# A change to a kernel

A Trainium2 kernel in raw Bass. Each change is traced through the code before it is run; then its result is given, and at the end why.

## The inputs

From the reference program:

~~~python
D_MODEL = 1024
BATCH = 1
SEQ = 1024
DEPTH = 2
CTX_LEN = 256
GRID_W = 64
NORM_EPS = 1e-6
N_MOD = 6
MIX_WIDTH = D_MODEL
SC_WIDTH = MIX_WIDTH // 2
SC_CONV = 3
SC_PAD_LEFT = 1
GLA_HEADS = 4
GLA_VALUE = MIX_WIDTH // 2
GLA_DV = GLA_VALUE // GLA_HEADS
GLA_DK = GLA_DV // 2
GLA_KEY = GLA_HEADS * GLA_DK
GLA_RANK = 16
GLA_TAU = 16.0
GLA_CHUNK = 64
EVEN_SIZES = (SC_WIDTH, SC_WIDTH, SC_WIDTH, GLA_KEY, GLA_VALUE)
EVEN_KV_SIZES = (GLA_KEY, GLA_VALUE, GLA_RANK, GLA_RANK)
EVEN_KV_START = 3 * SC_WIDTH + GLA_KEY + GLA_VALUE
EVEN_IN = EVEN_KV_START + GLA_KEY + GLA_VALUE + 2 * GLA_RANK
EVEN_OUT = SC_WIDTH + GLA_VALUE
LRU_WIDTH = MIX_WIDTH // 2
LRU_HEADS = 4
LRU_HEAD_DIM = LRU_WIDTH // LRU_HEADS
LRU_CONV = 4
LRU_PAD_LEFT = 2
LRU_C = 8.0
SG_WIDTH = MIX_WIDTH // 2
SG_GROUPS = 4
SG_GROUP_DIM = SG_WIDTH // SG_GROUPS
SG_CHUNK = 128
ODD_SIZES = (LRU_WIDTH, LRU_WIDTH, SG_WIDTH, SG_WIDTH)
ODD_IN = 2 * LRU_WIDTH + 2 * SG_WIDTH
N_EXPERTS = 16
~~~

The reference program's inputs, by name, type and shape:

~~~text
x: float32 [1, 1024, 1024]
c: float32 [1, 1024]
ctx: float32 [1, 256, 1024]
c_ctx: float32 [1024]
ada_w: float32 [2, 1024, 6144]
ada_b: float32 [2, 6144]
norm_mix_g: float32 [2, 1024]
norm_ffn_g: float32 [2, 1024]
norm_final_g: float32 [1024]
ev_w_in: float32 [1, 1024, 3104]
ev_conv_w: float32 [1, 3, 512]
ev_conv_b: float32 [1, 512]
ev_decay_up: float32 [1, 2, 16, 256]
ev_decay_b: float32 [1, 2, 256]
ev_norm_g: float32 [1, 512]
ev_w_out: float32 [1, 1024, 1024]
od_w_in: float32 [1, 1024, 2048]
od_conv_w: float32 [1, 4, 512]
od_conv_b: float32 [1, 512]
od_gate_a_w: float32 [1, 2, 4, 128, 128]
od_gate_a_b: float32 [1, 2, 512]
od_gate_x_w: float32 [1, 2, 4, 128, 128]
od_gate_x_b: float32 [1, 2, 512]
od_lambda: float32 [1, 2, 512]
od_sg_norm_g: float32 [1, 512]
od_sg_w: float32 [1, 4, 128, 128]
od_sg_b: float32 [1, 4, 128]
od_w_out: float32 [1, 1024, 1024]
moe_router: float32 [2, 1024, 16]
moe_w_gate: float32 [2, 16, 1024, 1024]
moe_w_up: float32 [2, 16, 1024, 1024]
moe_w_down: float32 [2, 16, 1024, 1024]
~~~

## The kernel

This version passes the check below. Parts that the changes do not touch are left out, as marked.

~~~python
from contextlib import ExitStack
import concourse.bass as bass
from concourse import mybir
F32 = mybir.dt.float32
F32R = mybir.dt.float32r
U32 = mybir.dt.uint32
ALU = mybir.AluOpType
ACT = mybir.ActivationFunctionType
AXX = mybir.AxisListType.X
P = 128
D = 1024
KC = D // P
TL = 8
TC = 2
NT = TL + TC
T = NT * P
LAT = TL * P
CTX = TC * P
BANK = 512
# ... lines 20 to 28 left out
NE = 16
# ... lines 30 to 33 left out
PIECE = 1024
E_BG, E_CG, E_XA, E_Q, E_G, E_K, E_V, E_LR = 0, 512, 1024, 1536, 1792, 2304, 2560, 3072
O_XB, O_GB, O_U, O_V = 0, 512, 1024, 1536
VEC = {}
# ... lines 38 to 41 left out
    VEC[_name] = _row
    _row += _n
NVEC = _row
def build(nc, I, out):
    ctx = ExitStack()
    with ctx:
# ... lines 48 to 57 left out
        vcol = sb("vcol", P)
# ... lines 59 to 71 left out
        gbS = bc[:, :].rearrange("p (c t) -> p c t", c=4)
# ... lines 73 to 75 left out
        router = sb("router", KC * NE)
# ... lines 77 to 80 left out
        vmv = sb("vmv", 2 * TL)
        vsd = sb("vsd", 2 * TL)
# ... lines 83 to 86 left out
        R_H, R_Hr = sb_twice("R_H", KC * T)
        R_C, R_Cr = sb_twice("R_C", KC * T)
        R_M, R_Mr = sb_twice("R_M", 15360)
        R_W, R_Wr = sb_twice("R_W", 11264)
        def tokens_of(region, k, c0, cn):
            if c0 < LAT:
                return region[:, LAT * k + c0:LAT * k + c0 + cn]
            return region[:, KC * LAT + CTX * k + c0 - LAT:KC * LAT + CTX * k + c0 - LAT + cn]
# ... lines 95 to 103 left out
        whigh = [R_Wr[:, a:a + PIECE] for a in high_at]
        wlow = [R_Wr[:, a:a + PIECE] for a in raw_at]
# ... lines 106 to 109 left out
        cat = R_C[:, :].rearrange("p (k t) -> p k t", k=KC)
# ... lines 111 to 115 left out
        TMP = [R_W[:, 6144 + T * i:6144 + T * (i + 1)] for i in range(4)]
        wout = R_W[:, 0:8192].rearrange("p (k n) -> p k n", k=KC)
        XB = [R_W[:, 8192 + D * i:8192 + D * (i + 1)] for i in range(2)]
        XN = R_W[:, 10240:11264]
# ... lines 120 to 126 stand in the diff
        attS = R_H[:, 7680:9728].rearrange("p (b r n) -> p b r n", b=2, r=2)
        TST = R_H[:, 9728:10240].rearrange("p (r b e) -> p r b e", r=2, b=2)
        SQ = [R_W[:, 8192 + 512 * i:8192 + 512 * (i + 1)] for i in range(2)]
        RS = [R_W[:, 9216 + 512 * i:9216 + 512 * (i + 1)] for i in range(2)]
        XC = R_M[:, 0:5120].rearrange("p (c t) -> p c t", c=4)
        HL = R_M[:, 5120:9216].rearrange("p (c t) -> p c t", c=4)
# ... lines 133 to 140 stand in the diff
        affT = R_M[:, 14336:14336 + LAT // 2]
        raw = [R_M[:, UNIT * s:UNIT * (s + 1)] for s in range(7)] + [R_H[:, 0:UNIT]]
        wlo = [R_Hr[:, UNIT * s:UNIT * (s + 1)] for s in range(1, 5)]
# ... lines 144 to 163 left out
        ps = ctx.enter_context(nc.psum_tensor("ps", [P, 8, BANK], F32))
        def wide(s, n):
            return ps[:, 3 * s:3 * s + 3, :].rearrange("p b n -> p (b n)")[:, 0:n]
# ... lines 167 to 181 left out
        even_units = [("lr", E_LR + 2 * RANK - P, 0), ("k0", E_K, 1), ("k1", E_K + P, 2), ("v3", E_V + 3 * P, 3),
                      ("v0", E_V, 0), ("v1", E_V + P, 1), ("v2", E_V + 2 * P, 2)]
        even_late = [(n, h + i, c + (h + i) * P) for h in (0, 2) for n, c in (("cg", E_CG), ("xa", E_XA), ("bg", E_BG)) for i in range(2)]
# ... lines 185 to 193 stand in the diff
        slot_of = [s for _, _, s in units]
        n_in_slot = [slot_of[:i + 1].count(slot_of[i]) + (len(range(slot_of[i], N_LATE, WS)) if i >= n_even else 0)
                     for i in range(len(units))]
        previous = [max([j for j in range(i) if slot_of[j] == slot_of[i]], default=None) for i in range(len(units))]
# ... lines 198 to 201 left out
        def gap_ada(i, part):
            group, place = i // 6, 2 * (i % 6) + part
            if place < KC:
# ... lines 205 to 219 stand in the diff
        for j in jobs:
            for e in emptied:
                emptied[e].append(emptied[e][-1] + (j[3] == e))
        job_at = {j[:2] + (i >= n_even_jobs,): i for i, j in enumerate(jobs)}
# ... lines 224 to 231 left out
        weight_low_done = sem("weight_low_done")
        h_high_done = sem("h_high_done")
        h_low_done = sem("h_low_done")
# ... lines 235 to 252 left out
        vector_own = sem("vector_own")
# ... lines 254 to 260 left out
        h_written_by_vector = sem("h_written_by_vector")
        h_written_by_scalar = sem("h_written_by_scalar")
        job_done = sem("job_done")
        job_emptied_by_scalar = sem("job_emptied_by_scalar")
# ... lines 265 to 286 left out
        mixed_high_done = sem("mixed_high_done")
        mixed_low_done = sem("mixed_low_done")
# ... lines 289 to 294 left out
        recurrent_part_done = sem("recurrent_part_done")
        spatial_gate_applied = sem("spatial_gate_applied")
        lru_item_done = sem("lru_item_done")
# ... lines 298 to 330 left out
        odd_weights_loaded = sem("odd_weights_loaded")
# ... lines 332 to 335 left out
        v_normed = sem("v_normed")
        v_statistics_done = sem("v_statistics_done")
        v_deviation_done = sem("v_deviation_done")
        spatial_mixed = sem("spatial_mixed")
# ... lines 340 to 348 left out
        logits_done = sem("logits_done")
# ... lines 350 to 357 left out
        class Chain:
            def __init__(self, eng, s):
                self.eng, self.s, self.n = eng, s, 0
            def mark(self, ins):
                self.n += 1
                ins.then_inc(self.s, 1)
                return self.n
            def do(self, ins):
                self.eng.wait_ge(self.s, self.mark(ins))
# ... lines 367 to 388 left out
        for i, (name, _, _) in enumerate(units):
            if name in ("v0", "v1", "v2", "v3"):
                used_when.append((v_tile_done, NT if name in ("v0", "v1") else 2 * NT))
            elif name in ("w0", "w1", "w2", "w3"):
                used_when.append((v_tile_done, 2 * NT + (TL if name in ("w0", "w1") else 2 * TL)))
            else:
                kind = ("lr", 0) if name == "lr" else (name[:-1], int(name[-1]))
                used_when.append((job_done, job_at[kind + (i >= n_even,)] + 1))
        SPLIT = [(0, BANK), (BANK, BANK), (2 * BANK, T - 2 * BANK)]
# ... lines 398 to 442 left out
        def act_late_ada(act):
            act.wait_ge(projected, NT)
            for a in LATE:
# ... lines 446 to 450 left out
                nc.scalar.copy(late_cols[a - 4], ps[:, 7 - 2 * (a - 4), :]).then_inc(late_columns_copied, 1)
# ... lines 452 to 460 left out
        def banks_free(pe, j):
            if j >= 2:
                if emptied["act"][j - 1]:
# ... lines 464 to 470 stand in the diff
            wh = whigh[slot_of[u]].rearrange("p (k n) -> p k n", k=KC)
            wl = wlow[slot_of[u]].rearrange("p (k n) -> p k n", k=KC)
            for part, (c0, cn) in enumerate(SPLIT):
                if c0 >= n:
# ... lines 475 to 482 stand in the diff
                if part < 2 and beside is not None:
                    what, at = gap_ada(beside, part)
                    if what == "unit":
                        if at == N_FIRST:
                            pe.wait_ge(v_tile_copied, 2 * NT)
                        ada(pe, at)
# ... lines 489 to 494 stand in the diff
            for k in range(KC):
                xh, xl = tokens_of(R_Hr, k, t * P, P), tokens_of(R_Cr, k, t * P, P)
# ... lines 497 to 510 left out
            ada_rows(pe, 0)
# ... lines 512 to 519 stand in the diff
                banks_free(pe, j)
                for c0, cn in SPLIT:
                    ins = pe.matmul(wide(j % 2, T)[:, c0:c0 + cn], decup[96:128, pd * P:(pd + 1) * P],
                                    lrT[96:128, c0:c0 + cn], start=True, stop=True)
                ins.then_inc(job_done, 1)
# ... lines 525 to 527 left out
            for x in range(2 * NT):
                half, t = divmod(x, NT)
                if t == 0:
                    pe.wait_ge(weight_low_done, max(index["v0"], index["v1"]) + 1 if half == 0 else index["v2"] + 1)
# ... lines 532 to 539 left out
        def pe_gla(pe):
            pe.wait_ge(constants_made, N_CONST)
            for p in range(2):
                pe.wait_ge(keys_decayed, p + 1)
                for g in range(5):
                    n = 5 * p + g
                    if p == 0 and g == 0:
                        pe.wait_ge(job_emptied_by_scalar, emptied["act"][n_even_jobs])
                        pe.wait_ge(job_emptied_by_vector, emptied["dve"][n_even_jobs])
# ... lines 549 to 630 left out
        def pe_wout(pe, l):
            nt = NT if l == 0 else TL
            n0 = norm0["ffn0"] if l == 0 else norm0["ffn1"]
            r0 = 0 if l == 0 else NT
            if l == 1:
                pe.wait_ge(job_emptied_by_scalar, emptied["act"][len(jobs)])
# ... lines 637 to 639 left out
            pe.wait_ge(wout_loaded[1], 16 * (l + 1))
            if l == 0:
# ... lines 642 to 648 stand in the diff
                        pe.wait_ge(residual_added, r0 + i - 1)
                    pe.wait_ge(mixed_high_done, r0 + i + 1)
                    pe.wait_ge(mixed_low_done, r0 + i + 1)
# ... lines 652 to 664 left out
                if 2 <= i <= nt + 1:
# ... lines 666 to 669 left out
                        pe.wait_ge(lowrank_weights_loaded, 32 + 16 * (l + 1))
# ... lines 671 to 677 stand in the diff
                    t = i - 3
# ... lines 679 to 688 left out
        def act_root(act, n):
            b = n % 2
            act.wait_ge(squares_summed, n + 1)
            nc.scalar.activation(st[:, 4 * b + 1:4 * b + 2], st[:, 4 * b:4 * b + 1], ACT.Sqrt,
                                 bias=epsc[:, 0:1], scale=1.0 / D).then_inc(root_taken, 1)
# ... lines 694 to 698 left out
        def act_blocks(act, n, l, t, bank):
            act.wait_ge(normed_transposed, n + 1)
            if t >= 2:
# ... lines 702 to 708 stand in the diff
            dve.wait_ge(normed_transposed, n + 1)
            if t >= 2:
# ... lines 711 to 717 stand in the diff
        def act_normed_out(act, n, t, bank):
            act.wait_ge(normed_transposed, n + 1)
            nc.scalar.copy(tile_of(R_C, 4, t), ps[:, bank + 1, :].rearrange("p (k t) -> p k t", k=4)).then_inc(
                h_written_by_scalar, 1)
        def dve_normed_out(dve, n, t, bank):
            dve.wait_ge(normed_transposed, n + 1)
            nc.vector.tensor_copy(tile_of(R_C, 0, t), ps[:, bank, :].rearrange("p (k t) -> p k t", k=4)).then_inc(
                h_written_by_vector, 1)
        MODULATED = [(c0, cn, k) for c0, cn in SPLIT for k in range(KC)]
# ... lines 727 to 747 left out
        def dve_h_rest(dve, full, c0, cn, k):
            dve.wait_ge(vector_own, full)
            nc.vector.tensor_tensor(tokens_of(R_Cr, k, c0, cn), tokens_of(R_C, k, c0, cn), tokens_of(R_Hr, k, c0, cn),
                                    ALU.subtract).then_inc(h_low_done, 1)
        def act_weight_high(act, u):
            act.wait_ge(unit_loaded[slot_of[u]], 16 * n_in_slot[u])
            nc.scalar.copy(whigh[slot_of[u]], wraw[slot_of[u]]).then_inc(weight_high_done, 1)
        def dve_weight_low(dve, u):
            dve.wait_ge(weight_high_done, u + 1)
            nc.vector.tensor_tensor(wlow[slot_of[u]], wraw[slot_of[u]], whigh[slot_of[u]],
                                    ALU.subtract).then_inc(weight_low_done, 1)
# ... lines 759 to 774 left out
        def dve_ada_columns(dve, a):
# ... lines 776 to 784 left out
            for w in range(2):
                src = columns_.rearrange("p (j q r) -> p r q j", j=4, q=4)[:, w]
# ... lines 787 to 790 left out
            if g in (0, 2):
                w_, blk, v0 = (0, 8, VEC["mix_g"]) if g == 0 else (1, 32, VEC["ffn_g"])
# ... lines 793 to 800 left out
        def act_even_job(act, own, j):
            kind, b, n, who = jobs[j]
# ... lines 803 to 841 left out
        def dve_even_job(dve, own, j):
            kind, b, n, who = jobs[j]
# ... lines 844 to 854 left out
            w0 = VEC["ev_conv_w"] + b
# ... lines 856 to 995 left out
        def dve_gates(dve, own, l, ne):
            if l == 1:
                dve.wait_ge(job_done, len(jobs))
# ... lines 999 to 1012 left out
            for c in range(4):
# ... lines 1014 to 1016 left out
                nc.vector.tensor_tensor(wlo_out[:, 2 * c:2 * c + 2, :], wout[:, 2 * c:2 * c + 2, :],
                                        whi_out[:, 2 * c:2 * c + 2, :], ALU.subtract).then_inc(wout_low_done, 1)
        def act_weights_high(act, l, c):
            act.wait_ge(wout_loaded[c // 3], 16 * (l + 1))
            if c == 0:
                if l == 0:
                    act.wait_ge(outputs_done, 10)
                else:
# ... lines 1025 to 1047 stand in the diff
                if m < 2:
                    act_weights_high(act, l, m)
                if l == 1:
                    act.wait_ge(recurrent_part_done, 1)
# ... lines 1052 to 1054 left out
        def dve_wout(dve, own, l):
            nt, n0, r0 = (NT, norm0["ffn0"], 0) if l == 0 else (TL, norm0["ffn1"], NT)
            ne = 64 + NE if l == 0 else 32 + NE
            dve_gates(dve, own, l, ne)
            for i in range(nt + 3):
                if i + 1 < nt:
                    dve_tile_low(dve, l, i + 1)
                if i < nt:
# ... lines 1063 to 1068 left out
                    nc.vector.tensor_tensor(XB[n % 2], XB[n % 2], y, ALU.add).then_inc(residual_added, 1)
                if 1 <= i <= nt:
                    dve_blocks(dve, n0 + i - 1, l, i - 1, 0)
                if 2 <= i <= nt + 1:
                    t, b = i - 2, 16 + 4 * (i % 2)
                    dve.wait_ge(logits_done, r0 + t + 1)
# ... lines 1075 to 1084 left out
                if i >= 3:
                    t = i - 3
                    dve.wait_ge(affinities_transposed, r0 + t + 1)
                    part, col = 32 * (t // (TL // 2)), (t % (TL // 2)) * P
# ... lines 1089 to 1117 left out
        def act_wout(act, own, l):
            nt, n0, r0 = (NT, norm0["ffn0"], 0) if l == 0 else (TL, norm0["ffn1"], NT)
# ... lines 1120 to 1144 left out
        def sp_wout(sp, l):
            nt, n0, r0 = (NT, norm0["ffn0"], 0) if l == 0 else (TL, norm0["ffn1"], NT)
            w = (I["ev_w_out"] if l == 0 else I["od_w_out"]).rearrange("l (k p) n -> (l p) k n", p=P)
            if l == 0:
                sp.wait_ge(job_done, n_even_jobs)
# ... lines 1150 to 1153 left out
            else:
                sp.wait_ge(job_done, len(jobs))
                sp.wait_ge(v_tile_done, 2 * NT + 2 * TL)
                sp.dma_start(wout[:, 0:6, :], w[:, 0:6, :]).then_inc(wout_loaded[0], 16)
                sp.wait_ge(lru_item_done, 8)
# ... lines 1159 to 1165 stand in the diff
                    if i >= 2:
                        sp.wait_ge(tile_stored[n % 2], 16 * xst_count[n - 2])
# ... lines 1168 to 1171 left out
                if i >= 1:
                    t, n = i - 1, n0 + i - 1
                    sp.wait_ge(residual_added, r0 + t + 1)
# ... lines 1175 to 1182 stand in the diff
        def act_square(act, n):
            if not before_mixer(n):
# ... lines 1185 to 1220 left out
        def load_first_unit(sp, l, u):
            w = (I["moe_w_gate"], I["moe_w_up"])[u // 4].rearrange("l e (j k p) n -> (l e j) p k n", j=4, p=P)
            sp.dma_start(raw[u].rearrange("p (k n) -> p k n", k=2), w[4 * NE * l + u % 4]).then_inc(raw_slot_loaded[u], 16)
        def sp_moe(sp, l):
# ... lines 1225 to 1227 left out
            def load(m, e, e2, odd):
                u, slot = first_unit(l, m, e, odd)
                for j in range(4):
# ... lines 1231 to 1240 left out
                    src = w[m][(n0 + e) * 4 + j] if isinstance(e, int) else \
# ... lines 1242 to 1250 left out
        def pe_moe(pe, l):
            n0 = NE * l
            C = CAPC if l == 0 else 0
            def unit(m, e, e2, odd, j, lo, hi, bank):
# ... lines 1255 to 1257 left out
                wh, wl = (x[j].rearrange("p (k n) -> p k n", k=2) for x in (whi, wlo))
# ... lines 1259 to 1354 left out
        def act_moe(act, l):
            n0 = NE * l
            C = CAPC if l == 0 else 0
# ... lines 1358 to 1445 left out
        def dve_moe(dve, l):
            n0 = NE * l
            C = CAPC if l == 0 else 0
# ... lines 1449 to 1489 left out
            def step(e2, odd):
# ... lines 1491 to 1532 left out
                if C:
                    src = ps[:, 7, 0:8 * C].rearrange("p (k h t) -> p h k t", k=4, h=2)
# ... lines 1535 to 1569 left out
        def pool_moe(pool, l):
            n0 = NE * l
            C = CAPC if l == 0 else 0
# ... lines 1573 to 1591 left out
            def scatter(count, first):
# ... lines 1593 to 1605 left out
                if C:
# ... lines 1607 to 1609 left out
                    pool.indirect_dma_start(out=xres, out_offset=bass.IndirectOffsetOnAxis(ap=gidx[0:C, 3:4], axis=0),
                                            in_=outc[0:C, :], in_offset=None, compute_op=ALU.add).then_inc(context_rows_scattered, 16)
# ... lines 1612 to 1637 left out
        def act_final(act):
            n0 = norm0["final"]
            act.wait_ge(rows_scattered, 16 * 2 * NE)
            for t in range(TL):
                q = 32 + 4 * t
                act.wait_ge(tile_in_loaded[t], 16 * 3)
                nc.scalar.activation(XN, FB[t], ACT.Square, accum_out=st[:, q:q + 1]).then_inc(squares_summed, 1)
                act.wait_ge(squares_summed, n0 + t + 1)
# ... lines 1646 to 1652 stand in the diff
                own.do(nc.vector.reciprocal(st[:, q + 2:q + 3], st[:, q + 1:q + 2]))
                nc.vector.scalar_tensor_tensor(out=FB[t], in0=FB[t], scalar=st[:, q + 2:q + 3], in1=bc[:, 3 * D:4 * D],
                                               op0=ALU.mult, op1=ALU.mult).then_inc(final_tile_done, 1)
        def pe_odd(pe):
# ... lines 1657 to 1659 left out
            pe.wait_ge(odd_weights_loaded, 64)
# ... lines 1661 to 1667 left out
            for kind, b in odd_order:
                if kind in ("ga", "gx"):
# ... lines 1670 to 1678 left out
                    ins.then_inc(job_done, 1)
                    j += 1
                elif kind == "v":
                    half, t = divmod(b, TL)
                    if t == 0:
                        pe.wait_ge(weight_low_done, index["w1" if half == 0 else "w3"] + 1)
# ... lines 1685 to 1707 stand in the diff
                    tile_in(act, n)
                    act_square(act, n)
                    act_root(act, n)
# ... lines 1711 to 1724 stand in the diff
                    nc.scalar.activation(vln[:, t, 256 * half:256 * half + 256], ps[:, 6 + b % 2, 0:256],
                                         ACT.Gelu_apprx_tanh).then_inc(v_gelu_done, 1)
# ... lines 1727 to 1734 left out
                act.wait_ge(job_done, j + 1)
                w = wide(j % 2, jobs[j][2])
                if kind == "xb":
                    nc.scalar.copy(TMP[b], w).then_inc(job_emptied_by_scalar, 1)
                elif kind in ("gb", "u"):
                    nc.scalar.activation(uS[b] if kind == "u" else gbS[:, b, :], w, ACT.Gelu_apprx_tanh).then_inc(job_emptied_by_scalar, 1)
                else:
                    c, d = b // 2, b % 2
                    x = 1 if kind == "gx" else 0
                    v0 = VEC["gate_x_b" if x else "gate_a_b"] + 4 * d + c
                    if b >= 1:
                        act.wait_ge(lru_item_done, b)
                    else:
                        act.wait_ge(odd_conv_done, 4)
                    nc.scalar.activation(TMP[x], w, ACT.Sigmoid, bias=vcol[:, v0:v0 + 1]).then_inc(job_emptied_by_scalar, 1)
                    if x:
                        m = 4 * d + c
                        act.wait_ge(job_emptied_by_scalar, emptied["act"][j + 1])
# ... lines 1753 to 1755 left out
                        act.wait_ge(lru_square_done, b + 1)
# ... lines 1757 to 1775 stand in the diff
                    for i, (a, z) in groups.items():
                        if b == TL + z - 1:
                            for t in range(a, z):
                                dve.wait_ge(v_gelu_done, TL + t + 1)
                                ins = nc.vector.bn_stats(vst[:, 6 * t:6 * t + 6], vln[:, t, :])
                            own.do(ins)
                            for t in range(a, z):
# ... lines 1783 to 1795 stand in the diff
                    tap = [vcol[:, w0 + 4 * i:w0 + 4 * i + 1] for i in range(4)]
                    own.do(nc.vector.tensor_scalar(XC[:, b, :], TMP[b], tap[2],
                                                   vcol[:, VEC["od_conv_b"] + b:VEC["od_conv_b"] + b + 1],
# ... lines 1799 to 1810 left out
                elif kind == "gx":
                    c, d = b // 2, b % 2
                    dve.wait_ge(job_emptied_by_scalar, emptied["act"][j + 1])
# ... lines 1814 to 1822 left out
                    if d == 0:
                        own.do(nc.vector.tensor_tensor_scan(h[:, LAT:T], TMP[0][:, LAT:T], TMP[1][:, LAT:T], 0.0,
                                                            ALU.mult, ALU.add))
                        nc.vector.tensor_tensor_scan(HL[:, c, :], TMP[0][:, 0:LAT], TMP[1][:, 0:LAT], h[:, T - 1:T],
                                                     ALU.mult, ALU.add).then_inc(lru_item_done, 1)
                    else:
                        rev = slice(None, None, -1)
                        own.do(nc.vector.tensor_tensor_scan(h[:, LAT:T][:, rev], TMP[0][:, LAT:T][:, rev],
                                                            TMP[1][:, LAT:T][:, rev], 0.0, ALU.mult, ALU.add))
                        own.do(nc.vector.tensor_tensor_scan(h[:, 0:LAT][:, rev], TMP[0][:, 0:LAT][:, rev],
# ... lines 1833 to 1861 stand in the diff
            own.do(pool.memset(ident[:, :], 0.0))
            pool.affine_select(out=ident[:, :], in_=ident[:, :], compare_op=ALU.not_equal, fill=1.0, base=0,
# ... lines 1864 to 1887 left out
        def _(sp):
# ... lines 1889 to 1898 left out
            for name, src, rows in small:
                sp.dma_start(vrow[VEC[name]:VEC[name] + rows, :],
                             flat(src).rearrange("(r n) -> r n", n=P)).then_inc(small_vectors_loaded, 16)
            sp.dma_start(adab_row[0:96, :], flat(I["ada_b"]).rearrange("(r n) -> r n", n=P)).then_inc(small_vectors_loaded, 16)
# ... lines 1903 to 1909 left out
            for d in range(2):
                sp.dma_start(decup[96 + RANK * d:96 + RANK * (d + 1), 256 * d:256 * (d + 1)], I["ev_decay_up"][0, d]).then_inc(lowrank_weights_loaded, 16)
# ... lines 1912 to 1930 left out
            for name in ("xb0", "xb1", "xb2"):
                load_unit(index[name])
            sp.wait_ge(rows_scattered, 16 * NE)
            sp.wait_ge(context_rows_scattered, 16 * NE)
# ... lines 1935 to 1941 stand in the diff
                load_unit(u)
# ... lines 1943 to 1956 left out
        def _(act):
# ... lines 1958 to 1962 left out
            for w, name in enumerate(("c", "c_ctx")):
                nc.scalar.activation(s3[:, :, w], vcol[:, VEC[name]:VEC[name] + KC], ACT.Silu).then_inc(cond_silu_done, 1)
# ... lines 1965 to 2077 left out
~~~

## The check

Each version is built for the chip and then run in the instruction-level simulator with its race detector on. The run must end, and the outputs must be finite and agree with the reference within bounds. A version can fail by a data race, a semaphore race, a deadlock, NaN or inf, wrong values, a read of memory that it has not written, or a refusal by the build. The simulator fills memory that was never written with NaN and refuses most reads of bytes that still belong to an earlier tile.

## Change 1, to the kernel above

~~~diff
--- before.py
+++ after.py
@@ -120,7 +120,8 @@
         whi_out = R_Hr[:, 0:8192].rearrange("p (k n) -> p k n", k=KC)
         wlo_out = R_Wr[:, 0:8192].rearrange("p (k n) -> p k n", k=KC)
         cathi = [R_Mr[:, 12288 + D * i:12288 + D * (i + 1)].rearrange("p (k t) -> p k t", k=KC) for i in range(2)]
-        hN = [R_H[:, 8192 + D * i:8192 + D * (i + 1)].rearrange("p (k t) -> p k t", k=KC) for i in range(2)]
+        hN = [[region[:, a + D * i:a + D * (i + 1)].rearrange("p (k t) -> p k t", k=KC) for i in range(2)]
+              for region, a in ((R_H, 8192), (R_M, 10240))]
         diag = [[R_H[:, 8192 + D * i:8192 + D * (i + 1)] for i in range(2)], [R_M[:, D * i:D * (i + 1)] for i in range(2)]]
         ktok = R_H[:, 0:2560].rearrange("p (t r d) -> p t r d", t=NT, r=2)
         SIN = R_H[:, 2560:7680].rearrange("p (r c e) -> p r c e", r=2, c=NCH)
@@ -133,8 +134,8 @@
         vln = R_M[:, 9216:13312].rearrange("p (t n) -> p t n", t=TL)
         sgw = R_M[:, 13312:13824].rearrange("p (g n) -> p g n", g=4)
         sgwT = R_M[:, 13824:14336].rearrange("p (g n) -> p g n", g=4)
-        sgb = R_M[:, 14848:15360].rearrange("p (g n) -> p g n", g=4)
-        cat1 = R_C[:, 0:8192].rearrange("p (k t) -> p k t", k=KC)
+        sgain = R_M[:, 14848:15360]
+        sgb = R_M[:, 14336:14848].rearrange("p (g n) -> p g n", g=4)
         catlo = [R_Cr[:, :].rearrange("p (k t) -> p k t", k=KC), R_Cr[:, 0:8192].rearrange("p (k t) -> p k t", k=KC)]
         gatew = [R_M[:, a:a + 512].rearrange("p (x d j) -> p x d j", x=2, d=2) for a in (14336, 13312)]
         uS = [R_H[:, 8192:9216], R_H[:, 9216:10240], R_C[:, 8192:9216], R_C[:, 9216:10240]]
@@ -185,9 +186,9 @@
         even_late += [("g", i, E_G + i * P) for i in range(4)] + [("q", i, E_Q + i * P) for i in range(2)]
         even_units += [(f"{n}{b}", col, i % 3) for i, (n, b, col) in enumerate(even_late)]
         odd_units = [("xb0", O_XB, 0), ("xb1", O_XB + P, 1), ("xb2", O_XB + 2 * P, 2), ("xb3", O_XB + 3 * P, 0),
-                     ("w0", O_V, 1), ("w1", O_V + P, 2), ("gb0", O_GB, 0), ("w2", O_V + 2 * P, 1), ("w3", O_V + 3 * P, 2),
-                     ("gb1", O_GB + P, 0), ("gb2", O_GB + 2 * P, 1), ("gb3", O_GB + 3 * P, 2),
-                     ("u0", O_U, 0), ("u1", O_U + P, 1), ("u2", O_U + 2 * P, 2), ("u3", O_U + 3 * P, 0)]
+                     ("w0", O_V, 1), ("w1", O_V + P, 2), ("gb0", O_GB, 0), ("gb1", O_GB + P, 0), ("gb2", O_GB + 2 * P, 0),
+                     ("gb3", O_GB + 3 * P, 0), ("w2", O_V + 2 * P, 1), ("w3", O_V + 3 * P, 2),
+                     ("u0", O_U, 0), ("u1", O_U + P, 0), ("u2", O_U + 2 * P, 1), ("u3", O_U + 3 * P, 2)]
         n_even = len(even_units)
         units = even_units + odd_units
         index = {name: i for i, (name, _, _) in enumerate(units)}
@@ -205,15 +206,15 @@
                 return "unit", N_FIRST + KC * group + place
             return ("rows", 1 + group) if place == 9 else (None, None)
         odd_order = [("xb", c) for c in range(4)]
-        fill = [[("v", i) for i in range(6)], [("v", 6), ("v", 7), ("gb", 0)],
-                [("v", i) for i in range(8, 14)], [("v", 14), ("v", 15), ("gb", 1)],
-                [("gb", 2)], [("gb", 3), ("u", 0)], [("u", 1)], [("u", 2), ("u", 3)]]
+        fill = [[("gb", 0)] + [("v", i) for i in (0, 1, 2)], [("gb", 1)] + [("v", i) for i in (3, 4, 5)],
+                [("gb", 2)] + [("v", i) for i in (6, 7)], [("gb", 3)] + [("v", i) for i in (8, 9, 10)],
+                [("u", 0)] + [("v", i) for i in (11, 12, 13)], [("u", 1)] + [("v", i) for i in (14, 15)],
+                [("u", 2)] + [("mix", t) for t in range(TL)], [("u", 3)]]
         for it in range(8):
             odd_order += [("ga", it), ("gx", it)] + fill[it]
-        split_behind = {("xb", 0): ["xb3"], ("xb", 1): ["w0"], ("xb", 2): ["w1"], ("xb", 3): ["gb0"], ("v", 7): ["w2", "w3"],
-                        ("gb", 0): ["gb1"], ("v", 15): ["gb2", "gb3"], ("gb", 1): ["u0"], ("gb", 2): ["u1"],
-                        ("gb", 3): ["u2"], ("u", 0): ["u3"]}
-        odd_jobs = [(k, i, T if k in ("xb", "ga", "gx") else LAT, "act") for k, i in odd_order if k != "v"]
+        split_behind = {("xb", 1): ["xb3", "w0"], ("xb", 2): ["w1"], ("xb", 3): ["gb0"], ("v", 2): ["gb1"], ("v", 5): ["gb2"],
+                        ("v", 7): ["gb3"], ("ga", 3): ["w2", "w3"], ("v", 10): ["u0"], ("v", 13): ["u1"], ("ga", 6): ["u2", "u3"]}
+        odd_jobs = [(k, i, T if k in ("xb", "ga", "gx") else LAT, "act") for k, i in odd_order if k not in ("v", "mix")]
         jobs = even_jobs + odd_jobs
         n_even_jobs = len(even_jobs)
         emptied = {"act": [0], "dve": [0]}
@@ -464,7 +465,7 @@
                     pe.wait_ge(job_emptied_by_scalar, emptied["act"][j - 1])
                 if emptied["dve"][j - 1]:
                     pe.wait_ge(job_emptied_by_vector, emptied["dve"][j - 1])
-        def job(pe, j, u, h_from=None, beside=None):
+        def job(pe, j, u, beside=None):
             n = jobs[j][2]
             banks_free(pe, j)
             pe.wait_ge(weight_low_done, u + 1)
@@ -475,8 +476,6 @@
                     break
                 o = wide(j % 2, n)[:, c0:c0 + cn]
                 for k in range(KC):
-                    if h_from is not None:
-                        pe.wait_ge(h_low_done, h_from + KC * part + k + 1)
                     pe.matmul(o, wh[:, k, :], tokens_of(R_Hr, k, c0, cn), start=(k == 0), stop=False)
                     pe.matmul(o, wh[:, k, :], tokens_of(R_Cr, k, c0, cn), start=False, stop=False)
                     ins = pe.matmul(o, wl[:, k, :], tokens_of(R_Hr, k, c0, cn), start=False, stop=(k == KC - 1))
@@ -489,6 +488,22 @@
                     elif what == "rows":
                         ada_rows(pe, at)
             ins.then_inc(job_done, 1)
+        def job_pair(pe, j, u, h_from):
+            banks_free(pe, j)
+            banks_free(pe, j + 1)
+            pe.wait_ge(weight_low_done, u + 2)
+            for part, (c0, cn) in enumerate(SPLIT):
+                for k in range(KC):
+                    pe.wait_ge(h_low_done, h_from + KC * part + k + 1)
+                    for x in range(2):
+                        o = wide((j + x) % 2, T)[:, c0:c0 + cn]
+                        wh = whigh[slot_of[u + x]].rearrange("p (k n) -> p k n", k=KC)
+                        wl = wlow[slot_of[u + x]].rearrange("p (k n) -> p k n", k=KC)
+                        pe.matmul(o, wh[:, k, :], tokens_of(R_Hr, k, c0, cn), start=(k == 0), stop=False)
+                        pe.matmul(o, wl[:, k, :], tokens_of(R_Hr, k, c0, cn), start=False, stop=False)
+                        ins = pe.matmul(o, wh[:, k, :], tokens_of(R_Cr, k, c0, cn), start=False, stop=(k == KC - 1))
+                        if part == len(SPLIT) - 1 and k == KC - 1:
+                            ins.then_inc(job_done, 1)
         def v_tile(pe, x, t, s):
             vh, vl = pair_of(high_at, s), pair_of(raw_at, s)
             o = ps[:, 6 + x % 2, 0:256].rearrange("p (u n) -> p u n", u=2)
@@ -512,8 +527,8 @@
         def pe_even(pe):
             pe.wait_ge(h_written_by_vector, NT)
             pe.wait_ge(h_written_by_scalar, NT)
-            for j in range(3):
-                job(pe, j, j, h_from=0 if j == 0 else None)
+            job_pair(pe, 0, 0, 0)
+            job(pe, 2, 2)
             j = 3
             pe.wait_ge(lowrank_weights_loaded, 32)
             for pd in range(4):
@@ -642,7 +657,7 @@
                 pe.wait_ge(outputs_scaled, 10)
             else:
                 pe.wait_ge(recurrent_part_done, 1)
-                pe.wait_ge(spatial_gate_applied, TL)
+                pe.wait_ge(spatial_gate_applied, TL + 4)
             for i in range(nt + 3):
                 if i < nt:
                     if i >= 2:
@@ -671,7 +686,7 @@
                     else:
                         pe.wait_ge(logit_exps_done, r0 + t)
                     for k in range(KC):
-                        ins = pe.matmul(ps[:, 2, 0:NE], hN[t % 2][:, k, :], router[:, k * NE:(k + 1) * NE],
+                        ins = pe.matmul(ps[:, 2, 0:NE], hN[l][t % 2][:, k, :], router[:, k * NE:(k + 1) * NE],
                                         start=(k == 0), stop=(k == KC - 1))
                     ins.then_inc(logits_done, 1)
                 if i >= 3:
@@ -702,7 +717,7 @@
                 act.wait_ge(logits_done, NT * l + t - 1)
             for k in range(KC // 2, KC):
                 sc_, sh_ = columns(l, 1, k, t)
-                ins = nc.scalar.activation(hN[t % 2][:, k, :], ps[:, bank + k // 4, (k % 4) * P:(k % 4 + 1) * P],
+                ins = nc.scalar.activation(hN[l][t % 2][:, k, :], ps[:, bank + k // 4, (k % 4) * P:(k % 4 + 1) * P],
                                            ACT.Identity, bias=sh_, scale=sc_)
             ins.then_inc(h_written_by_scalar, 1)
         def dve_blocks(dve, n, l, t, bank):
@@ -711,7 +726,7 @@
                 dve.wait_ge(logits_done, NT * l + t - 1)
             for k in range(KC // 2):
                 sc_, sh_ = columns(l, 1, k, t)
-                ins = nc.vector.tensor_scalar(hN[t % 2][:, k, :],
+                ins = nc.vector.tensor_scalar(hN[l][t % 2][:, k, :],
                                               ps[:, bank + k // 4, (k % 4) * P:(k % 4 + 1) * P], sc_, sh_,
                                               ALU.mult, ALU.add)
             ins.then_inc(h_written_by_vector, 1)
@@ -1025,23 +1040,30 @@
                     act.wait_ge(job_done, len(jobs))
                     act.wait_ge(v_tile_done, 2 * NT + 2 * TL)
             nc.scalar.copy(whi_out[:, 2 * c:2 * c + 2, :], wout[:, 2 * c:2 * c + 2, :]).then_inc(wout_high_done, 1)
+        def mixed_tile(l, i):
+            if l == 0:
+                return [(0, KC, cat[:, :, i * P:(i + 1) * P])]
+            return [(0, 4, HL[:, :, i * P:(i + 1) * P])] + \
+                   [(k, k + 2, region[:, KC * LAT:KC * T].rearrange("p (g t) -> p g t", g=2)[:, :, i * P:(i + 1) * P])
+                    for k, region in ((4, R_H), (6, R_C))]
         def act_tile_high(act, l, i):
-            src = (cat, cat1)[l]
             if i == 0:
                 if l == 0:
                     act.wait_ge(outputs_scaled, 10)
                     act.wait_ge(features_reloaded, 32)
                 else:
                     act.wait_ge(recurrent_part_done, 1)
-                    act.wait_ge(spatial_gate_applied, TL)
+                    act.wait_ge(spatial_gate_applied, TL + 4)
             if i >= 2:
                 act.wait_ge(projected, NT * l + i - 1)
-            nc.scalar.copy(cathi[i % 2], src[:, :, i * P:(i + 1) * P]).then_inc(mixed_high_done, 1)
+            for k0, k1, src in mixed_tile(l, i):
+                ins = nc.scalar.copy(cathi[i % 2][:, k0:k1, :], src)
+            ins.then_inc(mixed_high_done, 1)
         def dve_tile_low(dve, l, i):
-            src = (cat, cat1)[l]
             dve.wait_ge(mixed_high_done, NT * l + i + 1)
-            nc.vector.tensor_tensor(catlo[l][:, :, i * P:(i + 1) * P], src[:, :, i * P:(i + 1) * P], cathi[i % 2],
-                                    ALU.subtract).then_inc(mixed_low_done, 1)
+            for k0, k1, src in mixed_tile(l, i):
+                ins = nc.vector.tensor_tensor(catlo[l][:, k0:k1, i * P:(i + 1) * P], src, cathi[i % 2][:, k0:k1, :], ALU.subtract)
+            ins.then_inc(mixed_low_done, 1)
         def act_gates(act, l):
             for m, (row, _, _) in enumerate(gate_rows(l)):
                 n = (0 if l == 0 else 4) + m
@@ -1159,7 +1181,7 @@
                 sp.dma_start(wout[:, 6:8, :], w[:, 6:8, :]).then_inc(wout_loaded[1], 16)
             sl, sc_ = (x_rows, c_rows) if l == 0 else (xres, xres)
             if l == 1:
-                sp.wait_ge(spatial_gate_applied, TL)
+                sp.wait_ge(spatial_gate_applied, TL + 4)
             for i in range(nt + 1):
                 if i < nt:
                     n = n0 + i
@@ -1175,8 +1197,17 @@
                     sp.dma_start(xres[t * P:(t + 1) * P, :], XB[n % 2]).then_inc(tile_stored[n % 2], 16)
                     sp.wait_ge(tile_normed, n + 1)
                     sp.dma_start(xnd[t * P:(t + 1) * P, :], XN).then_inc(normed_stored, 16)
-                if 1 <= i <= 6:
+                if l == 0 and 1 <= i <= 6:
                     load_first_unit(sp, l, i - 1)
+                if l == 1 and 1 <= i <= 2:
+                    load_first_unit(sp, l, i - 1)
+                if l == 1 and i == 7:
+                    sp.wait_ge(mixed_low_done, NT + TL)
+                    for u in (2, 3, 4):
+                        load_first_unit(sp, l, u)
+                if l == 1 and i == nt:
+                    sp.wait_ge(logits_done, NT + TL)
+                    load_first_unit(sp, l, 5)
                 if i == 0:
                     sp.dma_start(router[:, :].rearrange("p (k e) -> p k e", e=NE),
                                  I["moe_router"][l].rearrange("(k p) e -> p k e", p=P)).then_inc(lowrank_weights_loaded, 16)
@@ -1646,7 +1677,7 @@
                 nc.scalar.activation(st[:, q + 1:q + 2], st[:, q:q + 1], ACT.Sqrt, bias=epsc[:, 0:1],
                                      scale=1.0 / D).then_inc(root_taken, 1)
         def dve_final(dve, own):
-            dve.wait_ge(odd_weights_loaded, 80)
+            dve.wait_ge(odd_weights_loaded, 96)
             for t in range(TL):
                 q = 32 + 4 * t
                 dve.wait_ge(root_taken, norm0["final"] + t + 1)
@@ -1685,23 +1716,28 @@
                     if b >= 2:
                         pe.wait_ge(v_gelu_done, b - 1)
                     v_tile(pe, b, t, 1)
-                else:
-                    job(pe, j, index[f"{kind}{b}"], h_from=len(MODULATED) if (kind, b) == ("xb", 0) else None)
+                elif kind == "mix":
+                    pe.wait_ge(v_normed, TL)
+                    if b >= 2:
+                        pe.wait_ge(spatial_gate_applied, b - 1)
+                    for g in range(4):
+                        ins = pe.matmul(ps[:, 6 + b % 2, g * P:(g + 1) * P], vln[:, b, g * P:(g + 1) * P], sgwT[:, g, :],
+                                        start=True, stop=True)
+                    ins.then_inc(spatial_mixed, 1)
+                elif (kind, b) == ("xb", 0):
+                    job_pair(pe, j, index["xb0"], len(MODULATED))
+                    j += 2
+                elif (kind, b) != ("xb", 1):
+                    job(pe, j, index[f"{kind}{b}"])
                     j += 1
-            pe.wait_ge(v_normed, TL)
-            for t in range(TL):
-                if t >= 2:
-                    pe.wait_ge(spatial_gate_applied, t - 1)
-                for g in range(4):
-                    ins = pe.matmul(ps[:, 6 + t % 2, g * P:(g + 1) * P], vln[:, t, g * P:(g + 1) * P], sgwT[:, g, :],
-                                    start=True, stop=True)
-                ins.then_inc(spatial_mixed, 1)
         groups = {0: (0, 3), 1: (3, 6), 2: (6, 8)}
         def act_gate_weights(act, c):
             for x, name in enumerate(("od_gate_a_w", "od_gate_x_w")):
                 act.dma_start(gatew[c % 2][:, x], I[name][0, :, c].rearrange("d i j -> i d j")).then_inc(gate_weights_loaded[c % 2], 16)
         def act_odd(act, own):
             n0 = norm0["mix1"]
+            for name in ("xb0", "xb1", "xb2"):
+                act_weight_high(act, index[name])
             for t in range(NT + 1):
                 if t < NT:
                     n = n0 + t
@@ -1711,14 +1747,14 @@
                 if t >= 1:
                     act_normed_out(act, n0 + t - 1, t - 1, 2 * ((t - 1) % 2))
             act_h_high(act, 1, n0)
-            for name in ("xb0", "xb1", "xb2"):
-                act_weight_high(act, index[name])
             act.wait_ge(spatial_weights_transposed, 1)
             nc.scalar.copy(sgwT.rearrange("p g n -> p (g n)"), ps[:, 7, :]).then_inc(spatial_weights_copied, 1)
             act.wait_ge(spatial_weights_copied, 1)
             act_gate_weights(act, 1)
             j = n_even_jobs
             for kind, b in odd_order:
+                if kind == "mix":
+                    continue
                 if kind == "v":
                     half, t = divmod(b, TL)
                     act.wait_ge(v_tile_done, 2 * NT + b + 1)
@@ -1757,19 +1793,21 @@
                         nc.scalar.activation(TMP[2], TMP[2], ACT.Sqrt).then_inc(lru_root_done, 1)
                         if d == 1 and c < 2:
                             act_gate_weights(act, c + 2)
+                        if d == 1 and c == 2:
+                            act.dma_start(sgb, I["od_sg_b"].rearrange("l g i -> (l g) i").partition_broadcast(P)).then_inc(odd_weights_loaded, 16)
                 for name in split_behind.get((kind, b), ()):
                     act_weight_high(act, index[name])
                 j += 1
         def dve_odd(dve, own):
             n0 = norm0["mix1"]
+            for name in ("xb0", "xb1", "xb2"):
+                dve_weight_low(dve, index[name])
             for t in range(NT + 1):
                 if t < NT:
                     dve_norm(dve, own, n0 + t)
                 if t >= 1:
                     dve_normed_out(dve, n0 + t - 1, t - 1, 2 * ((t - 1) % 2))
             dve_h_low(dve, own, 1)
-            for name in ("xb0", "xb1", "xb2"):
-                dve_weight_low(dve, index[name])
             j = n_even_jobs
             for kind, b in odd_order:
                 if kind == "v":
@@ -1783,13 +1821,31 @@
                                 ins = nc.vector.bn_aggr(vmv[:, 2 * t:2 * t + 2], vst[:, 6 * t:6 * t + 6])
                             ins.then_inc(v_statistics_done, 1)
                             dve.wait_ge(v_deviation_done, i + 1)
-                            own.do(nc.vector.reciprocal(vsd[:, 8 + a:8 + z], vsd[:, a:z]))
+                            dve.wait_ge(odd_weights_loaded, 64)
+                            nc.vector.reciprocal(vsd[:, 8 + a:8 + z], vsd[:, a:z])
                             for t in range(a, z):
-                                nc.vector.tensor_scalar(vln[:, t, :], vln[:, t, :], vmv[:, 2 * t:2 * t + 1],
-                                                        vsd[:, 8 + t:9 + t], ALU.subtract, ALU.mult).then_inc(v_normed, 1)
+                                ins = nc.vector.scalar_tensor_tensor(out=vln[:, t, :], in0=vln[:, t, :], scalar=vmv[:, 2 * t:2 * t + 1],
+                                                                     in1=sgain, op0=ALU.subtract, op1=ALU.mult)
+                            own.do(ins)
+                            for t in range(a, z):
+                                nc.vector.tensor_scalar(vln[:, t, :], vln[:, t, :], vsd[:, 8 + t:9 + t], None,
+                                                        ALU.mult).then_inc(v_normed, 1)
                     for name in split_behind.get((kind, b), ()):
                         dve_weight_low(dve, index[name])
                     continue
+                if kind == "mix":
+                    dve.wait_ge(spatial_mixed, b + 1)
+                    dve.wait_ge(odd_weights_loaded, 80)
+                    own.mark(nc.vector.tensor_tensor(vln[:, b, :].rearrange("p (g n) -> p g n", g=4),
+                                                     ps[:, 6 + b % 2, :].rearrange("p (g n) -> p g n", g=4), sgb, ALU.add))
+                    dve.wait_ge(vector_own, own.n)
+                    dve.sem_inc(spatial_gate_applied, 1)
+                    if b == TL - 1:
+                        for g in range(3):
+                            dve_gate_applied(dve, g)
+                    continue
+                if (kind, b) == ("u", 3):
+                    dve_gate_applied(dve, 3)
                 if kind == "xb":
                     dve.wait_ge(job_emptied_by_scalar, emptied["act"][j + 1])
                     w0 = VEC["od_conv_w"] + b
@@ -1833,29 +1889,18 @@
                                                             TMP[1][:, 0:LAT][:, rev], h[:, LAT:LAT + 1],
                                                             ALU.mult, ALU.add))
                         nc.vector.tensor_tensor(HL[:, c, :], HL[:, c, :], h[:, 0:LAT], ALU.add).then_inc(lru_item_done, 1)
+                        dve.wait_ge(lru_item_done, b + 1)
+                        dve.wait_ge(job_emptied_by_scalar, emptied["act"][job_at[("gb", c, True)] + 1])
+                        ins = nc.vector.tensor_tensor(HL[:, c, :], HL[:, c, :], gbS[:, c, :], ALU.mult)
+                        if c == 3:
+                            ins.then_inc(recurrent_part_done, 1)
                 for name in split_behind.get((kind, b), ()):
                     dve_weight_low(dve, index[name])
                 j += 1
-            dve.wait_ge(lru_item_done, 8)
-            dve.wait_ge(job_emptied_by_scalar, emptied["act"][len(jobs)])
-            dve.wait_ge(job_done, len(jobs))
-            for c in range(4):
-                ins = nc.vector.tensor_tensor(cat1[:, c, :], gbS[:, c, :], HL[:, c, :], ALU.mult)
-            ins.then_inc(recurrent_part_done, 1)
-            for t in range(TL):
-                dve.wait_ge(spatial_mixed, t + 1)
-                for g in range(4):
-                    o = ps[:, 6 + t % 2, g * P:(g + 1) * P]
-                    v0 = VEC["sg_norm_g"] + g
-                    ins = nc.vector.scalar_tensor_tensor(out=o, in0=o, scalar=vcol[:, v0:v0 + 1], in1=sgb[:, g, :],
-                                                         op0=ALU.mult, op1=ALU.add)
-                own.do(ins)
-                for pair, region in enumerate((R_H, R_C)):
-                    u2 = region[:, KC * LAT:KC * T].rearrange("p (g t) -> p g t", g=2)[:, :, t * P:(t + 1) * P]
-                    ins = nc.vector.tensor_tensor(cat1[:, 4 + 2 * pair:6 + 2 * pair, t * P:(t + 1) * P], u2,
-                                                  ps[:, 6 + t % 2, 256 * pair:256 * (pair + 1)].rearrange("p (g t) -> p g t", g=2),
-                                                  ALU.mult)
-                ins.then_inc(spatial_gate_applied, 1)
+        def dve_gate_applied(dve, g):
+            dve.wait_ge(job_emptied_by_scalar, emptied["act"][job_at[("u", g, True)] + 1])
+            u3 = uS[g].rearrange("p (t n) -> p t n", t=TL)
+            nc.vector.tensor_tensor(u3, u3, vln[:, :, g * P:(g + 1) * P], ALU.mult).then_inc(spatial_gate_applied, 1)
         @block.gpsimd
         def _(pool):
             own = Chain(pool, pool_own)
@@ -1935,7 +1980,7 @@
             for t in range(NT):
                 sp.dma_start(xin[t], tok_tile(xres, xres[LAT:T, :], t)).then_inc(tile_in_loaded[t], 16)
             sp.dma_start(sgw, I["od_sg_w"].rearrange("l g i j -> i (l g) j")).then_inc(odd_weights_loaded, 16)
-            sp.dma_start(sgb, I["od_sg_b"].rearrange("l g i -> (l g) i").partition_broadcast(P)).then_inc(odd_weights_loaded, 16)
+            sp.dma_start(sgain, I["od_sg_norm_g"][0].partition_broadcast(P)).then_inc(odd_weights_loaded, 16)
             for x, name in enumerate(("od_gate_a_w", "od_gate_x_w")):
                 sp.dma_start(gatew[0][:, x], I[name][0, :, 0].rearrange("d i j -> i d j")).then_inc(odd_weights_loaded, 16)
             for u in range(index["xb3"], len(units)):
~~~

### Trace

1. Hunks in order.
- `hN` becomes `hN[l]`: R_H 8192:10240, or R_M 10240:12288 for l=1.
- `sgain` takes R_M 14848:15360. `sgb` moves to R_M 14336:14848, beside `gatew[0]`. `cat1` goes.
- `odd_units`, `fill` and `split_behind` are reordered, and "mix" entries are added.
- `job_pair` interleaves jobs j and j+1 in banks 0-2 and 3-5. It is used for even jobs 0,1 and for xb0,xb1.
- Waits on `spatial_gate_applied` become TL+4 = 12.
- `mixed_tile` reads HL, R_H 8192+ and R_C 8192+.
- `sp_wout` staggers the first MoE loads for l=1.
- `dve_final` waits for 96.
- Splits of xb0..xb2 move ahead of the norms.
- The gain is applied to `vln`, the bias after mixing, and gb and u are multiplied in place.

2. Slots. In order: xb0:0 xb1:1 xb2:2 xb3:0 w0:1 w1:2 gb0:0 gb1:0 gb2:0 gb3:0 w2:1 w3:2 u0:0 u1:0 u2:1 u3:2. `weight_high_done, u + 1` demands that splits come in unit order. `split_behind` gives xb3,w0 | w1 | gb0 | gb1 | gb2 | gb3 | w2,w3 | u0 | u1 | u2,u3, in the sequence of `odd_order`. That matches.

3. Can a split wait for ever? gb1 (previous gb0) is split behind v2, after gb0. gb3 (previous gb2) is behind v7. w2 (previous w0) needs `v_tile_done` 2*NT+TL, which v7 supplies, and its split is behind ga3. PE then meets ga3, gx3, gb3 and v8, and only v8 needs w3. u0 (previous gb3) is behind v10. u1 (previous u0, in fill[4]) is behind v13. u2 and u3 need v15 from fill[5] and are split behind ga6. Every load has its predecessor's use earlier in order, so no cycle appears.

4. `job_pair`. `banks_free(pe, j + 1)` needs jobs up to j-1 emptied, all earlier jobs, so it does not wait on itself. For part 0 of the even pair, x=0 writes bank 0 and x=1 bank 3. A `start` clears only its own bank, so the two open groups keep their bits. At part 2, k=7 both x increment `job_done`, giving two counts. Act takes xb0 and then xb1. PE skips ("xb", 1), since j moved by 2. The `weight_low_done, u + 2` for the even pair needs unit 1 split. The splitting line is left out, but splits and h subtraction do not wait on these jobs in the printed code.

5. The v normalisation. `own.do(nc.vector.reciprocal` lost its wait. Is `vsd` read stale? The reader is the later `tensor_scalar`, behind `own.do(ins)` on the last of the `scalar_tensor_tensor` instructions. VectorE is strict FIFO, so the reciprocal has finished too. The result is (v-mean)·gain·rstd, with gain along the channel axis of a token-major tile. The old code multiplied by gain after mixing over tokens, which commutes. `odd_weights_loaded, 64` covers sgw, sgain and two gatew loads.

6. `sgb` over `gatew[0]`. Channel block c=2 uses `gatew[0]` in ga4, gx4, ga5 and gx5. Act issues the sgb DMA at gx5 after `act.wait_ge(job_done, j + 1)`, so PE is done. c=3 uses `gatew[1]`, at 13312. The count goes 64 to 80, and DVE waits for 80 at mix. Could the later load of the final gain meet that 80? It writes bc 3D:4D, which is gbS[3], so it must come after gx7; its issuing line is left out. With it the total is 96, which `dve_final` asks for.

7. Mix. For t=0 PE writes bank 6 after `v_normed, TL`. DVE had waited `v_gelu_done` 16 before that, so v14 in bank 6 and v15 in bank 7 have been read. t=2 waits for count 1 and t=7 for 6. DVE's increment follows `dve.wait_ge(vector_own, own.n)`, so the sequencer increment is a real completion signal. DVE overwrites `vln[:, b, :]` after `spatial_mixed, b + 1`, when PE has read it. The output is channel by token, so `vln[:, t, g*P+n]` matches `u3` as (t n). ADD has one PSUM input and one SBUF input, which is legal.

8. Count of `spatial_gate_applied`: 8 from mixes, 3 at b=7, 1 at u3, making 12. The gates for g=0..2 wait on u0..u2 emptied, all before the mixes or at their head. `job_at` keys exist for them. The `vln` reads follow the `vector_own` wait.

9. HL times gbS. At b=2c+1 the add increments `lru_item_done` to b+1 and DVE waits for it. gb0 is in fill[0], before gx1, and gb3 in fill[3], before gx7. The c=3 product increments `recurrent_part_done`, and in-order completion covers c=0..2. Products 0..2 touch separate rows of HL.

10. wout, l=1. `mixed_tile` gives 4+2+2 = 8 chunks, and shapes [P,4,128] and [P,2,128] fit `cathi[:, k0:k1]`. `catlo[1]` covers R_C 0:8192, clear of u at 8192+. `whi_out` covers R_H 0:8192, clear of u as well. `cathi` 12288:14336 meets old vln, already read under count 12. `hN[1]` 10240:12288 also lies in old vln, and its writers follow `normed_transposed`, downstream of the same count.

11. First MoE loads. If UNIT is 2048 (k=2 by 1024), raw2..raw4 are 4096:10240, over HL. They wait `mixed_low_done, NT + TL` = 18. DVE issues low tile 7 at its step 6, before `residual_added` for tile 6, so SP at i=7 cannot hang there. ACT's HL reads precede those lows. raw5 is hN[1] and waits `logits_done, NT + TL`, after SP has made its last store at i=8, so PE is not kept waiting. raw0 and raw1 at i=1,2 lie over XC and diag, behind `residual_added`.

12. wout loads. R_W 0:6144 waits for all jobs and v tiles, 6144:8192 for `lru_item_done, 8`, and XB for 12. The new HL product reads neither TMP nor h.

13. Early splits of xb0..xb2. Act now writes `whigh` before the norms, hence possibly before `rows_scattered`. Does a scatter or MoE matmul still use those bytes? `act_weight_high` waits `unit_loaded`, and those loads were already issued before the `rows_scattered` wait. `high_at`, the MoE buffers in R_W and the waits ahead of the loads are left out, so this remains open rather than shown.

14. Is the `sgain` source shape right? `od_sg_norm_g[0]` must be 512 long. The bn_stats over 512 columns suggests it; the declaration is left out.

15. Weighing. Counts, slots, banks and lifetimes agree on every printed path. The riskiest new access is the early `whigh` write, closed only in part by `act.wait_ge(unit_loaded[slot_of[u]], ...)`. If it failed, it would be a data race. Next comes sgb over gatew[0], closed by `act.wait_ge(job_done, j + 1)`. The forecast is a pass.

Verdict before the run: it passes the check (chance of passing: 80 in 100).

### Result

The version passed the check. It also gave the right result on a Trainium2 chip.

## Why change 1 passed

A near version failed with a data race:

~~~text
RaceCondition: Single-core race (core 0)
READ(R_H) without proper synchronization with prior op WRITE(R_H) which is DVE instruction #1418, but this READ is only synchronized with DVE instructions through #1414.
Prior Instruction I-14271 : DVE TensorScalarPtr out=[dt.float32@R_H_set+8576:[[10240, 128], [1, 128]]] in=[dt.float32@ps_set+384:[[4096, 128], [1, 128]], dt.float32@scg_set+54:[[64, 128], [1, 1]], dt.float32@modc_set+150:[[192, 128], [1, 1]]] op0=AluOpType.mult reverse0=False op1=AluOpType.add reverse1=False apply_transpose=False is_tensor_scalar_addr=False is_scalar_tensor_tensor=False is_tensor_tensor_scan=False negate_second_output=False  update:S[h_written_by_vector]++1
[cut]
~~~

From that version to this one:

~~~diff
--- before.py
+++ after.py
@@ -121,5 +121,6 @@
         wlo_out = R_Wr[:, 0:8192].rearrange("p (k n) -> p k n", k=KC)
         cathi = [R_Mr[:, 12288 + D * i:12288 + D * (i + 1)].rearrange("p (k t) -> p k t", k=KC) for i in range(2)]
-        hN = [R_H[:, 8192 + D * i:8192 + D * (i + 1)].rearrange("p (k t) -> p k t", k=KC) for i in range(2)]
+        hN = [[region[:, a + D * i:a + D * (i + 1)].rearrange("p (k t) -> p k t", k=KC) for i in range(2)]
+              for region, a in ((R_H, 8192), (R_M, 10240))]
         diag = [[R_H[:, 8192 + D * i:8192 + D * (i + 1)] for i in range(2)], [R_M[:, D * i:D * (i + 1)] for i in range(2)]]
         ktok = R_H[:, 0:2560].rearrange("p (t r d) -> p t r d", t=NT, r=2)
@@ -686,5 +687,5 @@
                         pe.wait_ge(logit_exps_done, r0 + t)
                     for k in range(KC):
-                        ins = pe.matmul(ps[:, 2, 0:NE], hN[t % 2][:, k, :], router[:, k * NE:(k + 1) * NE],
+                        ins = pe.matmul(ps[:, 2, 0:NE], hN[l][t % 2][:, k, :], router[:, k * NE:(k + 1) * NE],
                                         start=(k == 0), stop=(k == KC - 1))
                     ins.then_inc(logits_done, 1)
@@ -717,5 +718,5 @@
             for k in range(KC // 2, KC):
                 sc_, sh_ = columns(l, 1, k, t)
-                ins = nc.scalar.activation(hN[t % 2][:, k, :], ps[:, bank + k // 4, (k % 4) * P:(k % 4 + 1) * P],
+                ins = nc.scalar.activation(hN[l][t % 2][:, k, :], ps[:, bank + k // 4, (k % 4) * P:(k % 4 + 1) * P],
                                            ACT.Identity, bias=sh_, scale=sc_)
             ins.then_inc(h_written_by_scalar, 1)
@@ -726,5 +727,5 @@
             for k in range(KC // 2):
                 sc_, sh_ = columns(l, 1, k, t)
-                ins = nc.vector.tensor_scalar(hN[t % 2][:, k, :],
+                ins = nc.vector.tensor_scalar(hN[l][t % 2][:, k, :],
                                               ps[:, bank + k // 4, (k % 4) * P:(k % 4 + 1) * P], sc_, sh_,
                                               ALU.mult, ALU.add)
@@ -1199,10 +1200,13 @@
                 if l == 0 and 1 <= i <= 6:
                     load_first_unit(sp, l, i - 1)
-                if l == 1 and 1 <= i <= 3:
-                    load_first_unit(sp, l, (0, 1, 5)[i - 1])
+                if l == 1 and 1 <= i <= 2:
+                    load_first_unit(sp, l, i - 1)
                 if l == 1 and i == 7:
                     sp.wait_ge(mixed_low_done, NT + TL)
                     for u in (2, 3, 4):
                         load_first_unit(sp, l, u)
+                if l == 1 and i == nt:
+                    sp.wait_ge(logits_done, NT + TL)
+                    load_first_unit(sp, l, 5)
                 if i == 0:
                     sp.dma_start(router[:, :].rearrange("p (k e) -> p k e", e=NE),
~~~

The riskiest place is the out-projection of layer 1. `mixed_tile(1, i)` now reads the spatial gate product in place: `region[:, KC * LAT:KC * T]` of R_H is 8192:10240, so tile i reads columns 128·i to 128·i+127 of each `uS` block until tile 7.

The old `hN` held its two tiles in those same columns. In the near version the message names a DVE write at `R_H_set+8576`, 128 columns wide. That is `hN[0]` with k=3 (8192+384), and also tile 3 of `uS[0]`. `dve_blocks` for an even tile such as 0 writes it while tiles up to 7 are still being split. The reader's text is cut; it is likely ACT's copy of tile 3 in `act_tile_high`, whose printed waits do not include `h_written_by_vector`. A wait for that write in the reader would not save the values, since the product would already be overwritten.

The passing version sets `(R_M, 10240)` for layer 1: columns 10240:12288, clear of HL (5120:9216) and `cathi` (from 12288), with the old `vln` there dead once the count of 12 is reached. `raw[5]` covers the same columns if UNIT is 2048, so its load moved behind `sp.wait_ge(logits_done, NT + TL)`. The rule that decides comes from the code's address overlap and the message.

The trace in hindsight. The forecast was right. Steps 10 and 11 decided it: they place `hN[1]` in dead `vln` columns and hold the load of raw5 until 18 logits increments. One statement is false: step 1 puts `sgb` beside `gatew[0]`, but both are R_M 14336:14848, the same columns, as step 6 then treats them. Recounted: 8+3+1 = 12 gate increments, 64+16+16 = 96 weight increments, and 10240:12288 lies inside 9216:13312. The gap is that step 10 checks `whi_out` against u but never says why `hN` had to leave R_H, the point on which the near version failed. Step 13 left the early `whigh` write open on left-out lines; the pass settles it for the simulator, and the chip gave right values. Steps 4, 6 and 14 also leaned on left-out lines, and step 11 assumed UNIT.

To carry over. When a change drops a gathered copy and lets a later loop read the source in place, list every buffer aliased to that source that the same loop writes, and compare columns tile by tile. Then check the new home of any moved buffer against loads issued early into it.
